# A change to a kernel

A Trainium2 kernel in raw Bass. Each change is traced through the code before it is run; then its result is given, and at the end why.

## The inputs

From the reference program:

~~~python
D_MODEL = 1024
BATCH = 1
SEQ = 1024
DEPTH = 1
D_MIX = D_MODEL
GLA_HEADS = 4
GLA_DV = D_MIX // 2 // GLA_HEADS
GLA_DK = GLA_DV // 2
GLA_RANK = 16
GLA_GATE_TAU = 16.0
GLA_CHUNK = 64
SWA_HEADS = 8
SWA_KV_HEADS = 2
SWA_HEAD_DIM = D_MIX // 2 // SWA_HEADS
SWA_WINDOW = 128
N_EXPERTS = 32
TOP_K = 4
D_FF = D_MODEL
SWIGLU_LIMIT = 7.0
SWIGLU_ALPHA = 1.702
MOE_BLOCK = 128
NORM_EPS = 1e-5
SPLIT_SIZES = (
    GLA_HEADS * GLA_DK,
    GLA_HEADS * GLA_DK,
    GLA_HEADS * GLA_DV,
    GLA_HEADS * GLA_DV,
    GLA_RANK,
    SWA_HEADS * SWA_HEAD_DIM,
    SWA_KV_HEADS * SWA_HEAD_DIM,
    SWA_KV_HEADS * SWA_HEAD_DIM,
)
D_IN = sum(SPLIT_SIZES)
D_CAT = GLA_HEADS * GLA_DV + SWA_HEADS * SWA_HEAD_DIM
kernel_name = "hymba_gla_swa_sink_moe"
_drawn_inputs = setup_inputs
def setup_inputs(seed: int = 0) -> dict:
    key = jax.random.key(seed)
    ks = jax.random.split(key, 20)
    f32 = jnp.float32
    def nrm(k, shape, scale):
        return jax.random.normal(k, shape, f32) * scale
    Ly = DEPTH
    return {
        "x": nrm(ks[0], (BATCH, SEQ, D_MODEL), 1.0),
        "norm1_g": 1.0 + nrm(ks[1], (Ly, D_MODEL), 0.02),
        "w_in": nrm(ks[2], (Ly, D_MODEL, D_IN), D_MODEL ** -0.5),
        "w_alpha_up": nrm(ks[3], (Ly, GLA_RANK, GLA_HEADS * GLA_DK), GLA_RANK ** -0.5),
        "b_alpha": nrm(ks[4], (Ly, GLA_HEADS * GLA_DK), 0.1) + 2.0,
        "gla_norm_g": 1.0 + nrm(ks[5], (Ly, GLA_DV), 0.02),
        "swa_sinks": nrm(ks[6], (Ly, SWA_HEADS), 0.5),
        "swa_norm_g": 1.0 + nrm(ks[7], (Ly, SWA_HEAD_DIM), 0.02),
        "w_out": nrm(ks[8], (Ly, D_CAT, D_MODEL), D_CAT ** -0.5),
        "norm2_g": 1.0 + nrm(ks[9], (Ly, D_MODEL), 0.02),
        "w_router": nrm(ks[10], (Ly, D_MODEL, N_EXPERTS), D_MODEL ** -0.5),
        "b_router": nrm(ks[11], (Ly, N_EXPERTS), 0.01),
        "w_glu": nrm(ks[12], (Ly, N_EXPERTS, D_MODEL, D_FF), D_MODEL ** -0.5),
        "b_glu": nrm(ks[13], (Ly, N_EXPERTS, D_FF), 0.01),
        "w_lin": nrm(ks[14], (Ly, N_EXPERTS, D_MODEL, D_FF), D_MODEL ** -0.5),
        "b_lin": nrm(ks[15], (Ly, N_EXPERTS, D_FF), 0.01),
        "w_down": nrm(ks[16], (Ly, N_EXPERTS, D_FF, D_MODEL), D_FF ** -0.5),
        "b_down": nrm(ks[17], (Ly, N_EXPERTS, D_MODEL), 0.01),
        "final_g": 1.0 + nrm(ks[18], (D_MODEL,), 0.02),
    }
def setup_inputs(seed=0):
    import zlib
    import numpy as np
    out = dict(_drawn_inputs(seed))
    spreads = {}
    factors = {'swa_sinks': 8.0, 'b_glu': 8.0, 'b_lin': 22.288, 'b_down': 8.0, 'final_g': 8.439}
    for name, (base, spread) in spreads.items():
        noise = np.random.default_rng([zlib.crc32(name.encode()), seed]).standard_normal(out[name].shape)
        drawn = base * np.exp(spread * noise) if base else spread * noise
        out[name] = __import__('jax').numpy.asarray(drawn.astype(out[name].dtype))
    for name, factor in factors.items():
        out[name] = (out[name] * factor).astype(out[name].dtype)
    return out
~~~

## The kernel

This version passes the check below. Parts that the changes do not touch are left out, as marked.

~~~python
from contextlib import ExitStack
import concourse.bass as bass
from concourse import mybir
F32, F32R = mybir.dt.float32, mybir.dt.float32r
I32, U32 = mybir.dt.int32, mybir.dt.uint32
ALU, ACT = mybir.AluOpType, mybir.ActivationFunctionType
AX_X = mybir.AxisListType.X
P = 128
SEQ, D = 1024, 1024
TILES = SEQ // P
KT = D // P
EPS = 1e-5
GLA_HEADS, GLA_DK, GLA_DV, RANK, CHUNK, TAU = 4, 64, 128, 16, 64, 16.0
PAIRS = GLA_HEADS // 2
CHUNKS = SEQ // CHUNK
SWA_HEADS, KV_HEADS, DH, WINDOW = 8, 2, 64, 128
# ... lines 17 to 25 left out
EXPERTS, TOP_K, DFF, LIMIT, ALPHA = 32, 4, 1024, 7.0, 1.702
GROUP_ROWS = 2 * P
MAX_GROUPS = (TOP_K * SEQ + EXPERTS * (GROUP_ROWS - 1)) // GROUP_ROWS
GROUPS = MAX_GROUPS + 1
BLOCKS = 2 * GROUPS
SPARE = TOP_K * SEQ
def project(nc, x, norm1_g, w_in, ident, qaT, kaT, va, ra, qbT, kbT, vbz):
    HALF = KT // 2
    SLOTS = 4
    units = [
# ... lines 36 to 41 left out
    with ExitStack() as ctx:
        def sb(name, shape, dt=F32):
            return ctx.enter_context(nc.sbuf_tensor(name, shape, dt))
        def sem(name):
            return ctx.enter_context(nc.semaphore(name))
        uTh, uTl = sb("uTh", [P, KT, SEQ], F32R), sb("uTl", [P, KT, SEQ], F32R)
        raw = sb("w_in_raw", [P, SLOTS, HALF, 256])
        wh, wl = sb("w_in_hi", [P, SLOTS, HALF, 256], F32R), sb("w_in_lo", [P, SLOTS, HALF, 256], F32R)
# ... lines 50 to 57 left out
        g1_loaded, eps_set, w_loaded = sem("g1_loaded"), sem("eps1_set"), [sem(f"w_in_loaded{i}") for i in range(SLOTS)]
        summed, rooted, inverted, normed = sem("x_summed"), sem("x_rooted"), sem("x_inverted"), sem("x_normed_s")
        uT_turned, uT_hi, uT_lo = sem("uT_turned"), sem("uT_hi"), sem("uT_lo")
        w_hi, w_lo, unit_done = sem("w_in_hi_s"), sem("w_in_lo_s"), sem("unit_done")
# ... lines 62 to 77 left out
        with nc.Block() as block:
# ... lines 79 to 104 left out
            def _(act):
# ... lines 106 to 117 left out
                def split(h):
                    act.wait_ge(w_loaded[h % SLOTS], arrived(h))
                    if h >= SLOTS:
                        act.wait_ge(unit_done, (h - SLOTS) // 2 + 1)
                    n = width(h // 2)
                    nc.scalar.activation(wh[:, h % SLOTS, :, 0:n], raw[:, h % SLOTS, :, 0:n], ACT.Copy).then_inc(w_hi, 1)
# ... lines 124 to 134 left out
            def _(dve):
# ... lines 136 to 151 left out
                def split(h):
                    dve.wait_ge(w_hi, h + 1)
                    n = width(h // 2)
                    nc.vector.tensor_tensor(wl[:, h % SLOTS, :, 0:n], raw[:, h % SLOTS, :, 0:n],
                                            wh[:, h % SLOTS, :, 0:n].bitcast(F32), ALU.subtract).then_inc(w_lo, 1)
# ... lines 157 to 167 left out
            def _(pe):
# ... lines 169 to 178 left out
                for n, (u, c, at, _, wide) in enumerate(outs):
# ... lines 180 to 185 left out
                    for k in range(KT):
                        slot, kk = (2 * u + k // HALF) % SLOTS, k % HALF
# ... lines 188 to 200 left out
def gla(nc, w_alpha_up, b_alpha, ident, qaT, kaT, va, vbz, cat):
    with ExitStack() as ctx:
        def sb(name, shape, dt=F32):
            return ctx.enter_context(nc.sbuf_tensor(name, shape, dt))
        def sem(name):
            return ctx.enter_context(nc.semaphore(name))
        zT = sb("zT", [RANK, SEQ])
        w_up, b_up = sb("w_alpha", [RANK, PAIRS * P]), sb("b_alpha", [P, PAIRS])
        soft, gate, cum = (sb(n, [P, PAIRS, SEQ]) for n in ("softplus", "log_gate", "log_gate_sum"))
# ... lines 210 to 391 left out
def swa(nc, swa_sinks, ident, qbT, kbT, vbz, cat):
    units = [(n, g) for n in range(TILES) for g in range(KV_HEADS)]
    with ExitStack() as ctx:
        def sb(name, shape, dt=F32):
            return ctx.enter_context(nc.sbuf_tensor(name, shape, dt))
        def sem(name):
            return ctx.enter_context(nc.semaphore(name))
# ... lines 399 to 538 left out
def mix_out(nc, x, w_out, gla_norm_g, swa_norm_g, norm2_g, w_router, b_router, ident, ra, cat, logits, h_rows, hn_rows):
    GG = GLA_HEADS + SWA_HEADS
    with ExitStack() as ctx:
        def sb(name, shape, dt=F32):
            return ctx.enter_context(nc.sbuf_tensor(name, shape, dt))
        def sem(name):
            return ctx.enter_context(nc.semaphore(name))
        raw = sb("w_out_raw", [P, 2, D])
        wh, wl = sb("w_out_hi", [P, KT, D], F32R), sb("w_out_lo", [P, KT, D], F32R)
# ... lines 548 to 562 left out
        w_loaded, w_hi, w_lo = [sem(f"w_out_loaded{i}") for i in range(2)], sem("w_out_hi_s"), sem("w_out_lo_s")
# ... lines 564 to 573 left out
        with nc.Block() as block:
# ... lines 575 to 604 left out
            def _(act):
# ... lines 606 to 610 left out
                for k in range(KT):
                    act.wait_ge(w_loaded[k % 2], 16 * (k // 2 + 1))
                    nc.scalar.activation(wh[:, k, :], raw[:, k % 2, :], ACT.Copy).then_inc(w_hi, 1)
# ... lines 614 to 622 left out
                def turn(t):
                    for half in range(2):
# ... lines 625 to 627 left out
                        nc.scalar.activation(cTh[:, half * 4:half * 4 + 4, :], ps_t[half][:].rearrange("p (k n) -> p k n", k=4),
                                             ACT.Copy).then_inc(t_hi, 1)
                root(0)
                turn(0)
                for t in range(TILES):
# ... lines 633 to 641 left out
                    nc.scalar.activation(rms2[:, t:t + 1], ss2[:, t:t + 1], ACT.Sqrt, bias=eps[:], scale=1.0 / D).then_inc(h_rooted, 1)
                    for half in range(2):
# ... lines 644 to 648 left out
                        nc.scalar.activation(hnT[:, half * 4:half * 4 + 4, :], ps_t[half][:].rearrange("p (k n) -> p k n", k=4),
                                             ACT.Copy).then_inc(hnT_done, 1)
            @block.vector
            def _(dve):
                nc.vector.memset(eps[:], EPS).then_inc(eps_set, 1)
                dve.wait_ge(gains_loaded, 16 * GG)
                for k in range(KT):
                    dve.wait_ge(w_hi, k + 1)
                    nc.vector.tensor_tensor(wl[:, k, :], raw[:, k % 2, :], wh[:, k, :].bitcast(F32), ALU.subtract).then_inc(w_lo, 1)
                def norm(t):
# ... lines 659 to 662 left out
                    nc.vector.reduce_sum(ss[:, GLA_HEADS:GG], sq[:, 512:D].rearrange("p (h v) -> p h v", v=DH), AX_X).then_inc(grouped, 1)
# ... lines 664 to 670 left out
                    nc.vector.tensor_tensor(a, a, rstd[:, 0:GLA_HEADS].unsqueeze(2).to_broadcast([P, GLA_HEADS, GLA_DV]), ALU.mult).then_inc(scaled, 1)
                    nc.vector.tensor_tensor(b, b, rstd[:, GLA_HEADS:GG].unsqueeze(2).to_broadcast([P, SWA_HEADS, DH]), ALU.mult).then_inc(scaled, 1)
# ... lines 673 to 677 left out
                def turn(t):
                    for half in range(2):
                        dve.wait_ge(t_hi, 2 * t + half + 1)
                        nc.vector.tensor_tensor(cTl[:, half * 4:half * 4 + 4, :], ps_t[half][:].rearrange("p (k n) -> p k n", k=4),
                                                cTh[:, half * 4:half * 4 + 4, :].bitcast(F32), ALU.subtract).then_inc(t_lo, 1)
# ... lines 683 to 686 left out
                for t in range(TILES):
# ... lines 688 to 703 left out
                    nc.vector.tensor_tensor(logits[:, t, :], ps_l[:, 0:EXPERTS], b_r[:], ALU.add).then_inc(logit_done, 1)
            @block.tensor
            def _(pe):
# ... lines 707 to 718 left out
                for t in range(TILES):
# ... lines 720 to 722 left out
                    for k in range(KT):
                        if t == 0:
                            pe.wait_ge(w_lo, k + 1)
# ... lines 726 to 735 left out
                    for half in range(2):
                        if t + 1 < TILES:
                            pe.wait_ge(t_lo, 2 * (t + 1) + half + 1)
                        for k in range(4):
                            c = (half * 4 + k) * P
                            last = nc.tensor.transpose(ps_t[half][:, k * P:(k + 1) * P], hn[:, c:c + P], ident[:])
                        last.then_inc(hn_turned, 1)
                    pe.wait_ge(hnT_done, 2 * t + 2)
                    if t:
                        pe.wait_ge(logit_done, t)
# ... lines 746 to 752 stand in the diff
            return ctx.enter_context(nc.sbuf_tensor(name, shape, dt))
        def sem(name):
            return ctx.enter_context(nc.semaphore(name))
        best, where, where_f = sb("best", [P, T, 8]), sb("where", [P, T, 8], U32), sb("where_f", [P, T, 8])
# ... lines 757 to 763 left out
        before = sb("tiles_before", [P, T + 1, E])
# ... lines 765 to 772 left out
        ps_c = ctx.enter_context(nc.psum_tensor("count_ps", [P, 512], F32))
        ps_tok = ctx.enter_context(nc.psum_tensor("token_ps", [P, 512], F32))
        step, made, made0 = sem("dve_step"), sem("consts_made"), sem("ones_made")
        masked, prefixed = sem("routed_s"), sem("prefixed")
        gates_in, gates_exp = sem("gates_in"), sem("gates_exp")
        hot_ready, hot_used, tokens_ready = sem("hot_ready"), sem("hot_used"), sem("tokens_ready")
# ... lines 779 to 784 stand in the diff
                                        pattern=[[1, P]], channel_multiplier=-1).then_inc(made, 1)
                pairs_plus_1, spare_plus_1 = pair_iota[:], spare_iota[:]
                for ap, pattern, mult in ((e_iota[:], [[0, T], [1, E]], 0), (row_iota[:], [[1, P]], 0), (pairs_plus_1, [[1, TOP_K], [TOP_K * P, T]], TOP_K),
                                          (g_iota[:], [[1, GROUPS], [0, E]], 0), (spare_plus_1, [[0, GROUPS], [P, 2]], 1)):
                    base = 1 if ap is pairs_plus_1 else SPARE + 1 if ap is spare_plus_1 else 0
                    nc.gpsimd.iota(ap, pattern=pattern, base=base, channel_multiplier=mult, allow_small_or_imprecise_dtypes=True).then_inc(made, 1)
# ... lines 791 to 795 left out
            def _(dve):
                count = [0]
                def then(ins):
                    count[0] += 1
                    ins.then_inc(step, 1)
                    dve.wait_ge(step, count[0])
                v = nc.vector
                for t in range(T):
                    v.max(best[:, t, :], logits[:, t, :]).then_inc(step, 1)
                count[0] += T
                dve.wait_ge(step, count[0])
                for t in range(T):
                    v.max_index(where[:, t, :], best[:, t, :], logits[:, t, :]).then_inc(step, 1)
                count[0] += T
                dve.wait_ge(step, count[0])
                v.tensor_tensor(shifted[:], best[:, :, 0:TOP_K], best[:, :, 0:1].to_broadcast([P, T, TOP_K]), ALU.subtract).then_inc(gates_in, 1)
                then(v.tensor_copy(where_f[:], where[:]))
                dve.wait_ge(made, 6)
                for k in range(TOP_K):
                    v.tensor_tensor(hot[:, k], e_iota[:], where_f[:, :, k:k + 1].to_broadcast([P, T, E]), ALU.is_equal).then_inc(step, 1)
                count[0] += TOP_K
                dve.wait_ge(step, count[0])
# ... lines 818 to 839 left out
                for k in range(TOP_K):
                    v.tensor_tensor(tmp[:, k], hot[:, k], place[:], ALU.mult).then_inc(step, 1)
                count[0] += TOP_K
                dve.wait_ge(step, count[0])
# ... lines 844 to 878 left out
            def _(pe):
                pe.wait_ge(masked, 1)
                pe.wait_ge(made, 1)
                rows = mask[:].rearrange("p t e -> p (t e)")
                nc.tensor.matmul(ps_p[:, 0:T * E], below[:], rows, start=True, stop=True).then_inc(prefixed, 1)
                nc.tensor.matmul(ps_c[:, 0:T * E], ones[:], rows, start=True, stop=True).then_inc(prefixed, 1)
                for n in range(TOP_K * T):
                    pe.wait_ge(hot_ready, 2 * n + 2)
                    mm = nc.tensor.matmul(ps_tok[:, 0:BLOCKS], J[:, n % 4, :], R[:, n % 4, :], start=(n == 0), stop=(n == TOP_K * T - 1))
# ... lines 888 to 904 stand in the diff
        hTh, hTl = sb("hidT_hi", [P, 2, KT, P], F32R), sb("hidT_lo", [P, 2, KT, P], F32R)
        glu, sig, lin = sb("glu", [P, 2, DFF]), sb("glu_sigmoid", [P, 2, 512]), sb("lin", [P, 2, 512])
        hid = sb("hidden", [P, 2, DFF])
        y = sb("y", [P, 2, D])
# ... lines 909 to 930 stand in the diff
            return eng.value_load(last_group[0:1, 0:1], min_val=TOP_K * SEQ // GROUP_ROWS - 1, max_val=MAX_GROUPS - 1) + 1
        def expert_at(eng, s):
            return eng.value_load(group_expert[0:1, bass.ds(s, 1)], min_val=0, max_val=EXPERTS - 1)
# ... lines 934 to 1010 stand in the diff
                        act.wait_ge(swished, 2 * s + c)
                    nc.scalar.activation(sig[:, 0:nb], glu[:, 0:nb, c * 512:c * 512 + 512], ACT.Sigmoid, scale=ALPHA).then_inc(sig_done, 1)
                def piece(n, to, j, q):
# ... lines 1014 to 1031 stand in the diff
                    P0 = 4 if first else 8 * s
# ... lines 1033 to 1039 stand in the diff
                            if i in (2, 3):
                                piece(P0 + i - 2, hTh, 0, i - 2)
                            if i in (4, 5):
                                pieces2(P0 + i - 2, hTh, second_last, i - 4)
                            if i in (8, 9):
                                piece(P0 + i - 4, xTh, 0, i - 8)
                            if i in (10, 11):
                                pieces2(P0 + i - 4, xTh, second_next, i - 10)
# ... lines 1048 to 1054 stand in the diff
                        for q in (0, 1):
                            pieces2(P0 + 2 + q, xTh, second_next, q)
# ... lines 1057 to 1059 left out
                second = second_at(act, 0)
                for q in (0, 1):
# ... lines 1062 to 1080 stand in the diff
            @block.vector
# ... lines 1082 to 1104 stand in the diff
                    g = glu[:, 0:nb, c * 512:c * 512 + 512]
# ... lines 1106 to 1112 stand in the diff
                def swish(s, c, nb):
                    g = glu[:, 0:nb, c * 512:c * 512 + 512]
                    dve.wait_ge(sig_done, 2 * s + c + 1)
                    v.tensor_tensor(g, g, sig[:, 0:nb], ALU.mult).then_inc(swished, 1)
                def take_lin(s, c, bank, nb, done, units):
                    dve.wait_ge(half_done, done)
                    if not isinstance(s, int) or c:
                        dve.wait_ge(hid_done, 2 * s + c)
                    v.tensor_tensor(lin[:, 0:nb], ps_u[bank][:, 0:nb], rows_of(bias_l, c, nb), ALU.add).then_inc(unit_taken, 1)
                    dve.wait_ge(unit_taken, units + 1)
# ... lines 1123 to 1125 left out
                    v.scalar_tensor_tensor(out=hid[:, 0:nb, c * 512:c * 512 + 512], in0=lin[:, 0:nb], scalar=1.0,
                                           in1=glu[:, 0:nb, c * 512:c * 512 + 512], op0=ALU.add, op1=ALU.mult).then_inc(hid_done, 1)
# ... lines 1128 to 1138 stand in the diff
                    P0 = 4 if first else 8 * s
                    def bank(n):
                        return n % BANKS if first else unit_bank(n)
                    def evacuate(i):
                        if i in (2, 4):
                            for_blocks(dve, second, lambda nb: take_glu(s, i // 2 - 1, bank(i // 2 - 1), nb, base + i, 4 * s + i // 2 - 1))
# ... lines 1145 to 1150 left out
                    for i in range(UP if first else TURN):
                        if not first:
                            if i in (2, 3):
                                piece(P0 + i - 2, hTh, hTl, 0, i - 2)
                            if i in (4, 5):
                                pieces2(P0 + i - 2, hTh, hTl, second_last, i - 4)
                            if i in (8, 9):
                                piece(P0 + i - 4, xTh, xTl, 0, i - 8)
# ... lines 1159 to 1165 stand in the diff
                        for q in (0, 1):
                            pieces2(P0 + 2 + q, xTh, xTl, second_next, q)
                    evacuate(UP if first else TURN)
                second = second_at(dve, 0)
                for q in (0, 1):
# ... lines 1171 to 1178 stand in the diff
                last = second_at(dve, count - 1)
                for q in (0, 1):
# ... lines 1181 to 1187 stand in the diff
            def _(pe):
                count = groups_of(pe)
                def piece(n, of, j, q, guard=True):
                    if guard:
                        pe.wait_ge(piece_lo, n - 1)
                    for k in range(4):
                        c = (4 * q + k) * P
# ... lines 1195 to 1205 stand in the diff
                            k = 4 * k_half + kk
                            out = ps_u[bank][:, j]
                            nc.tensor.matmul(out, stat_hi[:, j, k, :], wh[:, slot, kk, :], start=(k == 0), stop=False)
                            nc.tensor.matmul(out, stat_hi[:, j, k, :], wl[:, slot, kk, :], start=False, stop=False)
# ... lines 1210 to 1216 stand in the diff
                    P0 = 4 if first else 8 * s
                    for i in range(UP if first else TURN):
                        if not first:
# ... lines 1220 to 1225 left out
                            if i == 8:
                                for j in (0, 1):
                                    pe.wait_ge(rows_loaded[j], 16 * (s + 2))
# ... lines 1229 to 1234 left out
                        if i % 2 == 0:
                            if unit >= 3:
                                pe.wait_ge(unit_taken, 4 * s + unit - 2)
                            elif not first:
# ... lines 1239 to 1241 left out
                                    pe.wait_ge(y_done, 2 * s + unit - 2)
                        if i == 0:
# ... lines 1244 to 1250 stand in the diff
                        for j in (0, 1):
                            pe.wait_ge(rows_loaded[j], 32)
                        for q in (0, 1):
                            piece(P0 + q, rows, 0, q)
                        for q in (0, 1):
                            pieces2(P0 + 2 + q, rows, second_next, q)
                second = second_at(pe, 0)
                for j in (0, 1):
                    pe.wait_ge(rows_loaded[j], 16)
# ... lines 1260 to 1273 left out
                for i in range(TURN - UP):
                    if i == 0:
# ... lines 1276 to 1282 stand in the diff
        def sb(name, shape, dt=F32):
            return ctx.enter_context(nc.sbuf_tensor(name, shape, dt))
        def sem(name):
            return ctx.enter_context(nc.semaphore(name))
# ... lines 1287 to 1296 left out
        with nc.Block() as block:
            @block.sync
            def _(sp):
                sp.dma_start(gf[:], final_g.partition_broadcast(P)).then_inc(g_loaded, 16)
                for t in range(TILES + 1):
                    if t < TILES:
                        if t >= BUFS:
                            sp.wait_ge(normed, t - BUFS + 1)
                        sp.dma_start(yt[:, t % BUFS], y_t[t]).then_inc(y_loaded[t % BUFS], 16)
                        sp.dma_start(ht[:, t % BUFS], h_t[t]).then_inc(h_loaded[t % BUFS], 16)
                    if t:
                        sp.wait_ge(normed, t)
                        sp.dma_start(o_t[t - 1], ot[:, (t - 1) % 2]).then_inc(stored[(t - 1) % 2], 16)
                for i in (0, 1):
                    sp.wait_ge(stored[i], 16 * (TILES // 2))
# ... lines 1312 to 1332 left out
            def _(act):
                act.wait_ge(eps_set, 1)
                for t in range(TILES):
# ... lines 1336 to 1338 left out
                    nc.scalar.activation(rms[:, t:t + 1], ss[:, t:t + 1], ACT.Sqrt, bias=eps[:], scale=1.0 / D).then_inc(rooted, 1)
def make_ident(nc, ctx):
    ident = ctx.enter_context(nc.sbuf_tensor("ident", [P, P], F32))
    zeroed, done = (ctx.enter_context(nc.semaphore(n)) for n in ("ident_zeroed", "ident_done"))
    with nc.Block() as block:
        @block.gpsimd
        def _(pool):
            nc.gpsimd.memset(ident[:], 0.0).then_inc(zeroed, 1)
            pool.wait_ge(zeroed, 1)
            nc.gpsimd.affine_select(out=ident[:], in_=ident[:], compare_op=ALU.not_equal, fill=1.0, base=0,
                                    pattern=[[-1, P]], channel_multiplier=1).then_inc(done, 1)
            pool.wait_ge(done, 1)
    return ident
# ... lines 1352 to 1360 stand in the diff
        group_expert, group_second, last_group = keep("group_expert", [1, GROUPS], I32), keep("group_second", [1, GROUPS], I32), keep("last_group", [1, 1], I32)
        with ExitStack() as mixer:
            def sb(name, shape, dt=F32):
                return mixer.enter_context(nc.sbuf_tensor(name, shape, dt))
            ra = sb("ra", [P, TILES, 512])
            with ExitStack() as attention:
                def at(name, shape):
                    return attention.enter_context(nc.sbuf_tensor(name, shape, F32, side="right"))
                qaT, kaT, va = at("qaT", [P, PAIRS, SEQ]), at("kaT", [P, PAIRS, SEQ]), at("va", [P, TILES, 512])
                qbT, kbT, vbz = at("qbT", [P, 4, SEQ]), at("kbT", [P, 1, SEQ]), at("vbz", [P, TILES, VZ])
                project(nc, x[0], norm1_g[0], w_in[0], ident, qaT, kaT, va, ra, qbT, kbT, vbz)
                cat = sb("cat", [P, TILES, D])
# ... lines 1373 to 1381 stand in the diff
def kernel(**inputs):
    import numpy as np
# ... lines 1384 to 1395 left out
~~~

## The check

Each version is built for the chip and then run in the instruction-level simulator with its race detector on. The run must end, and the outputs must be finite and agree with the reference within bounds. A version can fail by a data race, a semaphore race, a deadlock, NaN or inf, wrong values, a read of memory that it has not written, or a refusal by the build. The simulator fills memory that was never written with NaN and refuses most reads of bytes that still belong to an earlier tile.

## Change 1, to the kernel above

~~~diff
--- before.py
+++ after.py
@@ -746,7 +746,7 @@
                     for k in range(KT):
                         mm = nc.tensor.matmul(ps_l[:, 0:EXPERTS], hnT[:, k, :], w_r[:, k, :], start=(k == 0), stop=(k == KT - 1))
                     mm.then_inc(logit_ready, 1)
-def dispatch(nc, logits, gate, token_of, pair_of, group_expert, group_second, last_group):
+def dispatch(nc, logits, gate, token_of, pair_of, group_expert, group_second, last_group, first_sem):
     E, T = EXPERTS, TILES
     with ExitStack() as ctx:
         def sb(name, shape, dt=F32):
@@ -779,6 +779,7 @@
         with nc.Block() as block:
             @block.gpsimd
             def _(pool):
+                pool.sem_clear(range(first_sem, step.num))
                 nc.gpsimd.memset(ones[:], 1.0).then_inc(made0, 1)
                 pool.wait_ge(made0, 1)
                 nc.gpsimd.affine_select(out=below[:], in_=ones[:], compare_op=ALU.is_gt, fill=0.0, base=0,
@@ -888,17 +889,18 @@
                     mm.then_inc(hot_used, 1)
                 pe.wait_ge(hot_used, TOP_K * T)
                 pe.sem_inc(tokens_ready, 1)
-def experts(nc, hn_rows, w_glu, b_glu, w_lin, b_lin, w_down, b_down, ident, token_of, group_expert, group_second, last_group, pair_of, y_rows):
-    SLOTS = 4
+def experts(nc, hn_rows, w_glu, b_glu, w_lin, b_lin, w_down, b_down, ident, token_of, group_expert, group_second, last_group, pair_of, y_rows, unused):
+    RAW, SLOTS = 6, 4
     LEAD = SLOTS - 1
     UP, TURN = 8, 12
+    POOL_HALVES = (7, 11)
     BANKS = 3
     with ExitStack() as ctx:
         def sb(name, shape, dt=F32):
             return ctx.enter_context(nc.sbuf_tensor(name, shape, dt))
         def sem(name):
             return ctx.enter_context(nc.semaphore(name))
-        raw = sb("w_raw", [P, SLOTS, 4, 512])
+        raw = sb("w_raw", [P, RAW, 4, 512])
         wh, wl = sb("w_hi", [P, SLOTS, 4, 512], F32R), sb("w_lo", [P, SLOTS, 4, 512], F32R)
         rows = sb("group_rows", [P, 2, D])
         xTh, xTl = sb("xT_hi", [P, 2, KT, P], F32R), sb("xT_lo", [P, 2, KT, P], F32R)
@@ -909,22 +911,36 @@
         bias_g, bias_l, bias_d = sb("glu_bias", [P, DFF]), sb("lin_bias", [P, DFF]), sb("down_bias", [P, D])
         ps_t = [ctx.enter_context(nc.psum_tensor(f"piece_ps{i}", [P, 512], F32)) for i in range(2)]
         ps_u = [ctx.enter_context(nc.psum_tensor(f"unit_ps{i}", [P, 2, 512], F32)) for i in range(BANKS)]
-        w_loaded = [sem(f"w_loaded{i}") for i in range(SLOTS)]
-        w_hi, w_lo, half_done = sem("w_hi_s"), sem("w_lo_s"), sem("half_done")
+        w_loaded = [sem(f"w_loaded{i}") for i in range(RAW)]
+        w_hi, w_lo, w_lo_pool, half_done = sem("w_hi_s"), sem("w_lo_s"), sem("w_lo_pool_s"), sem("half_done")
+        up_spread, down_spread, zeroed = sem("up_bias_spread"), sem("down_bias_spread"), sem("y_zeroed")
         unit_taken = sem("unit_taken")
         rows_loaded = [sem(f"rows_loaded{i}") for i in range(2)]
         turned, piece_hi, piece_lo = sem("piece_turned"), sem("piece_hi"), sem("piece_lo")
         up_bias_loaded, down_bias_loaded = sem("up_bias_loaded"), sem("down_bias_loaded")
         clipped, sig_done, swished = sem("glu_clipped"), sem("glu_sig_done"), sem("glu_swished")
         lin_clipped, hid_done = sem("lin_clipped"), sem("hid_done")
-        act_ended, gather_begun = sem("act_ended"), sem("gather_begun")
+        act_ended, pool_waited = sem("act_ended"), sem("pool_waited")
         y_done, y_stored = sem("y_done"), sem("y_stored")
         y_free = sem("y_free")
         mats = [m.rearrange("e (k p) n -> e p k n", p=P) for m in (w_glu, w_lin, w_down)]
         def halves_before(s):
             return TURN * s - (TURN - UP)
-        def units_before(s):
-            return 6 * s - 2
+        def in_turn(n, first):
+            return n + TURN - UP if first else n
+        def raw_slot(n, first):
+            return (in_turn(n, first) + 2) % RAW
+        def loads_to(n, s, first):
+            return n // RAW + 1 if first else 2 * s - 1 + (n + 8) // RAW
+        def by_pool(n, first):
+            return in_turn(n, first) % TURN in POOL_HALVES
+        def wait_lo(eng, n, s, first):
+            m = in_turn(n, first)
+            pool_done = m // TURN * 2 + sum(m % TURN >= h for h in POOL_HALVES)
+            if by_pool(n, first):
+                eng.wait_ge(w_lo_pool, pool_done if first else 2 * s + pool_done)
+            else:
+                eng.wait_ge(w_lo, m - pool_done + 1 - (4 if first else 0) if first else 10 * s - 4 + m - pool_done + 1)
         def unit_bank(n):
             return (n - 2) % BANKS
         def groups_of(eng):
@@ -934,77 +950,117 @@
         def second_at(eng, s):
             return eng.value_load(group_second[0:1, bass.ds(s, 1)], min_val=0, max_val=1)
         def for_blocks(eng, second, emit):
-            with eng.If(second == 1):
+            with eng.If(second == 0):
+                emit(1)
+            with eng.Else():
                 emit(2)
-            with eng.Else():
-                emit(1)
         with nc.Block() as block:
             @block.sync
             def _(sp):
                 count = groups_of(sp)
-                def load(matrix, expert, column_half, k_half, slot, before):
-                    if before is not None:
-                        sp.wait_ge(w_lo, before)
+                def load(n, s, first, matrix, expert):
+                    slot, column_half, k_half = raw_slot(n, first), n // 2 % 2, n % 2
+                    if not first or n >= RAW:
+                        wait_lo(sp, n - RAW, s, first)
                     sp.dma_start(raw[:, slot], mats[matrix][bass.ds(expert, 1), :, k_half * 4:k_half * 4 + 4, column_half * 512:column_half * 512 + 512]
                                  .rearrange("e p k n -> p (e k) n")).then_inc(w_loaded[slot], 16)
-                def load_up(s, base):
+                def load_up(s, first):
                     expert = expert_at(sp, s)
-                    for i in range(UP):
-                        free = base + i - SLOTS + 1
-                        load(i // 4, expert, i // 2 % 2, i % 2, i % SLOTS, free if not isinstance(free, int) or free > 0 else None)
-                def load_down(s, base):
-                    expert = expert_at(sp, s)
-                    for i in range(TURN - UP):
-                        load(2, expert, i // 2, i % 2, i % SLOTS, base + i - SLOTS + 1)
-                load_up(0, 0)
+                    for n in range(UP):
+                        load(n, s, first, n // 4, expert)
+                load_up(0, True)
                 with sp.Fori(1, count) as s:
-                    load_up(s, halves_before(s))
-                    load_down(s - 1, halves_before(s) + UP)
-                load_down(count - 1, halves_before(count))
+                    load_up(s, False)
+                    expert = expert_at(sp, s - 1)
+                    for n in range(UP, TURN):
+                        load(n, s, False, 2, expert)
+                expert = expert_at(sp, count - 1)
+                for n in range(TURN - UP):
+                    load(n, count, False, 2, expert)
             @block.gpsimd
             def _(pool):
                 count = groups_of(pool)
+                indices, index_ready = sb("row_tokens", [P, 2], U32), sem("index_ready")
+                places, place_ready = sb("row_pairs", [P, 2], U32), sem("place_ready")
                 def gather(s):
+                    second = second_at(pool, s)
+                    nc.gpsimd.tensor_copy(indices[:], token_of[:, bass.ds(s * 2, 2)]).then_inc(index_ready, 1)
+                    pool.wait_ge(index_ready, s + 1)
+                    pool.sem_inc(pool_waited, 1)
                     def fetch(j):
                         pool.indirect_dma_start(rows[:, j, :], None, hn_rows, bass.IndirectOffsetOnAxis(ap=indices[:, j:j + 1], axis=0)
                                                 ).then_inc(rows_loaded[j], 16)
-                    nc.gpsimd.tensor_copy(indices[:], token_of[:, bass.ds(s * 2, 2)]).then_inc(index_ready, 1)
-                    pool.wait_ge(index_ready, s + 1)
-                    pool.sem_inc(gather_begun, 1)
                     fetch(0)
-                    fetch(1)
+                    with pool.If(second == 0):
+                        pool.dma_start(rows[0:1, 1, :], hn_rows[0:1, :]).then_inc(rows_loaded[1], 16)
+                    with pool.Else():
+                        fetch(1)
                 def store(s):
+                    second = second_at(pool, s)
                     nc.gpsimd.tensor_copy(places[:], pair_of[:, bass.ds(s * 2, 2)]).then_inc(place_ready, 1)
                     pool.wait_ge(place_ready, s + 1)
                     pool.wait_ge(y_done, 2 * s + 4)
-                    pool.sem_inc(gather_begun, 1)
-                    for j in (0, 1):
+                    pool.sem_inc(pool_waited, 1)
+                    def send(j):
                         pool.indirect_dma_start(y_rows, bass.IndirectOffsetOnAxis(ap=places[:, j:j + 1], axis=0), y[:, j, :], None
                                                 ).then_inc(y_stored, 16)
-                    pool.wait_ge(y_stored, 32 * (s + 1))
-                    pool.sem_inc(y_free, 1)
-                places, place_ready, y_zeroed = sb("row_pairs", [P, 2], U32), sem("place_ready"), sem("y_zeroed")
-                nc.gpsimd.memset(y[:], 0.0).then_inc(y_zeroed, 1)
-                pool.wait_ge(y_zeroed, 1)
-                indices, index_ready = sb("row_tokens", [P, 2], U32), sem("index_ready")
-                pool.sem_inc(y_free, 1)
+                    send(0)
+                    with pool.If(second == 0):
+                        pool.dma_start(unused[0:1], y[0:1, 1, :]).then_inc(y_stored, 16)
+                    with pool.Else():
+                        send(1)
+                def split(n, s, first):
+                    base = 0 if first else halves_before(s)
+                    pool.wait_ge(w_hi, base + n + 1)
+                    if not first or n >= SLOTS:
+                        pool.wait_ge(half_done, base + n - SLOTS + 1)
+                    nc.gpsimd.tensor_tensor(wl[:, n % SLOTS], raw[:, raw_slot(n, first)], wh[:, n % SLOTS].bitcast(F32), ALU.subtract
+                                            ).then_inc(w_lo_pool, 1)
+                def spread_up(s):
+                    pool.wait_ge(up_bias_loaded, 32 * (s + 1))
+                    pool.sem_inc(pool_waited, 1)
+                    nc.gpsimd.partition_broadcast(bias_g[:], bias_g[0:1, :]).then_inc(up_spread, 1)
+                    nc.gpsimd.partition_broadcast(bias_l[:], bias_l[0:1, :]).then_inc(up_spread, 1)
+                def spread_down(s):
+                    pool.wait_ge(down_bias_loaded, 16 * (s + 1))
+                    pool.sem_inc(pool_waited, 1)
+                    nc.gpsimd.partition_broadcast(bias_d[:], bias_d[0:1, :]).then_inc(down_spread, 1)
+                nc.gpsimd.memset(y[:], 0.0).then_inc(zeroed, 1)
+                pool.wait_ge(zeroed, 1)
+                for j in (0, 1):
+                    pool.dma_start(unused[j:j + 1], y[0:1, 1, :]).then_inc(y_stored, 16)
                 gather(0)
+                spread_up(0)
+                split(POOL_HALVES[0] - TURN + UP, 0, True)
                 pool.wait_ge(turned, 4)
                 gather(1)
+                split(POOL_HALVES[1] - TURN + UP, 0, True)
+                spread_up(1)
                 with pool.Fori(1, count) as s:
                     pool.wait_ge(turned, 8 * s)
                     gather(s + 1)
+                    spread_down(s - 1)
+                    split(POOL_HALVES[0], s, False)
+                    pool.wait_ge(y_stored, 32 * s)
+                    pool.sem_inc(y_free, 1)
+                    split(POOL_HALVES[1], s, False)
+                    spread_up(s + 1)
                     store(s - 1)
+                spread_down(count - 1)
+                pool.wait_ge(y_stored, 32 * count)
+                pool.sem_inc(y_free, 1)
                 store(count - 1)
+                pool.wait_ge(y_stored, 32 * (count + 1))
             @block.scalar
             def _(act):
                 count = groups_of(act)
-                def split(n, base, offset):
-                    slot = n % SLOTS
-                    act.wait_ge(w_loaded[slot], (base // SLOTS if isinstance(base, int) else offset) * 16 + 16 * (n // SLOTS + 1))
-                    if not isinstance(base, int) or base + n >= SLOTS:
-                        act.wait_ge(half_done, base + n - SLOTS + 1)
-                    nc.scalar.activation(wh[:, slot], raw[:, slot], ACT.Copy).then_inc(w_hi, 1)
+                def split(n, s, first):
+                    act.wait_ge(w_loaded[raw_slot(n, first)], 16 * loads_to(n, s, first))
+                    if not first:
+                        act.wait_ge(half_done, halves_before(s) + n - SLOTS + 1)
+                    elif n >= SLOTS:
+                        act.wait_ge(half_done, n - SLOTS + 1)
+                    nc.scalar.activation(wh[:, n % SLOTS], raw[:, raw_slot(n, first)], ACT.Copy).then_inc(w_hi, 1)
                 def sigmoid(s, c, nb, turns):
                     act.wait_ge(clipped, 2 * s + c + 1)
                     if turns or c:
@@ -1014,18 +1070,16 @@
                     act.wait_ge(turned, n + 1)
                     nc.scalar.activation(to[:, j, 4 * q:4 * q + 4, :], ps_t[q][:].rearrange("p (k n) -> p k n", k=4), ACT.Copy).then_inc(piece_hi, 1)
                 def pieces2(n, to, second, q):
-                    with act.If(second == 1):
-                        piece(n, to, 1, q)
-                    with act.Else():
+                    with act.If(second == 0):
                         act.wait_ge(piece_hi, n)
                         act.sem_inc(piece_hi, 1)
+                    with act.Else():
+                        piece(n, to, 1, q)
                 def load_up_bias(s):
                     expert = expert_at(act, s)
                     for to, of in ((bias_g, b_glu), (bias_l, b_lin)):
-                        act.dma_start(to[:], of[bass.ds(expert, 1), :].to_broadcast([P, DFF])).then_inc(up_bias_loaded, 16)
+                        act.dma_start(to[0:1, :], of[bass.ds(expert, 1), :]).then_inc(up_bias_loaded, 16)
                 def turn(s, first):
-                    base = 0 if first else halves_before(s)
-                    offset = None if first else 3 * s - 1
                     second, second_next = second_at(act, s), second_at(act, s + 1)
                     if not first:
                         second_last, last_expert = second_at(act, s - 1), expert_at(act, s - 1)
@@ -1033,7 +1087,7 @@
                     for i in range(UP if first else TURN):
                         if i == 1 and not first:
                             act.wait_ge(y_done, 2 * s)
-                            act.dma_start(bias_d[:], b_down[bass.ds(last_expert, 1), :].to_broadcast([P, D])).then_inc(down_bias_loaded, 16)
+                            act.dma_start(bias_d[0:1, :], b_down[bass.ds(last_expert, 1), :]).then_inc(down_bias_loaded, 16)
                         if i in (3, 5):
                             for_blocks(act, second, lambda nb: sigmoid(s, (i - 3) // 2, nb, not first))
                         if not first:
@@ -1048,7 +1102,7 @@
                         if i == 9:
                             act.wait_ge(hid_done, 2 * s + 2)
                             load_up_bias(s + 1)
-                        split(i + LEAD, base, offset)
+                        split(i + LEAD, s, first)
                     if first:
                         for q in (0, 1):
                             piece(P0 + q, xTh, 0, q)
@@ -1062,19 +1116,19 @@
                     piece(q, xTh, 0, q)
                 for q in (0, 1):
                     pieces2(2 + q, xTh, second, q)
-                for h in range(LEAD):
-                    split(h, 0, None)
+                for n in range(LEAD):
+                    split(n, 0, True)
                 turn(0, True)
                 with act.Fori(1, count) as s:
                     turn(s, False)
                 last, expert = second_at(act, count - 1), expert_at(act, count - 1)
                 act.wait_ge(y_done, 2 * count)
-                act.dma_start(bias_d[:], b_down[bass.ds(expert, 1), :].to_broadcast([P, D])).then_inc(down_bias_loaded, 16)
+                act.dma_start(bias_d[0:1, :], b_down[bass.ds(expert, 1), :]).then_inc(down_bias_loaded, 16)
                 for q in (0, 1):
                     piece(8 * count + q, hTh, 0, q)
                 for q in (0, 1):
                     pieces2(8 * count + 2 + q, hTh, last, q)
-                split(LEAD, halves_before(count), 3 * count - 1)
+                split(LEAD, count, False)
                 act.wait_ge(up_bias_loaded, 32 * (count + 1))
                 act.wait_ge(down_bias_loaded, 16 * count)
                 act.sem_inc(act_ended, 1)
@@ -1082,23 +1136,25 @@
             def _(dve):
                 count = groups_of(dve)
                 v = nc.vector
-                def split(n, base):
-                    slot = n % SLOTS
+                def split(n, s, first):
+                    if by_pool(n, first):
+                        return
+                    base = 0 if first else halves_before(s)
                     dve.wait_ge(w_hi, base + n + 1)
-                    if not isinstance(base, int) or base + n >= SLOTS:
+                    if not first or n >= SLOTS:
                         dve.wait_ge(half_done, base + n - SLOTS + 1)
-                    v.tensor_tensor(wl[:, slot], raw[:, slot], wh[:, slot].bitcast(F32), ALU.subtract).then_inc(w_lo, 1)
+                    v.tensor_tensor(wl[:, n % SLOTS], raw[:, raw_slot(n, first)], wh[:, n % SLOTS].bitcast(F32), ALU.subtract).then_inc(w_lo, 1)
                 dve.sem_inc(y_done, 2)
                 def piece(n, to_hi, to, j, q):
                     dve.wait_ge(piece_hi, n + 1)
                     v.tensor_tensor(to[:, j, 4 * q:4 * q + 4, :], ps_t[q][:].rearrange("p (k n) -> p k n", k=4),
                                     to_hi[:, j, 4 * q:4 * q + 4, :].bitcast(F32), ALU.subtract).then_inc(piece_lo, 1)
                 def pieces2(n, to_hi, to, second, q):
-                    with dve.If(second == 1):
-                        piece(n, to_hi, to, 1, q)
-                    with dve.Else():
+                    with dve.If(second == 0):
                         dve.wait_ge(piece_lo, n)
                         dve.sem_inc(piece_lo, 1)
+                    with dve.Else():
+                        piece(n, to_hi, to, 1, q)
                 def rows_of(bias, c, nb):
                     return bias[:, c * 512:c * 512 + 512].unsqueeze(1).to_broadcast([P, nb, 512])
                 def take_glu(s, c, bank, nb, done, units):
@@ -1106,7 +1162,7 @@
                     dve.wait_ge(half_done, done)
                     if not isinstance(s, int):
                         dve.wait_ge(hid_done, 2 * s)
-                    dve.wait_ge(up_bias_loaded, 32 * (s + 1))
+                    dve.wait_ge(up_spread, 2 * (s + 1))
                     v.tensor_tensor(g, ps_u[bank][:, 0:nb], rows_of(bias_g, c, nb), ALU.add).then_inc(unit_taken, 1)
                     dve.wait_ge(unit_taken, units + 1)
                     v.tensor_scalar(g, g, LIMIT, None, ALU.min).then_inc(clipped, 1)
@@ -1128,11 +1184,10 @@
                 def take_down(s, c, bank, nb, done):
                     dve.wait_ge(y_free, s + 1)
                     dve.wait_ge(half_done, done)
-                    dve.wait_ge(down_bias_loaded, 16 * (s + 1))
+                    dve.wait_ge(down_spread, s + 1)
                     v.tensor_tensor(y[:, 0:nb, c * 512:c * 512 + 512], ps_u[bank][:, 0:nb], rows_of(bias_d, c, nb), ALU.add).then_inc(y_done, 1)
                 def turn(s, first):
                     base = 0 if first else halves_before(s)
-                    units = 0 if first else units_before(s)
                     second, second_next = second_at(dve, s), second_at(dve, s + 1)
                     if not first:
                         second_last = second_at(dve, s - 1)
@@ -1159,7 +1214,7 @@
                             if i in (10, 11):
                                 pieces2(P0 + i - 4, xTh, xTl, second_next, i - 10)
                         evacuate(i)
-                        split(i + LEAD, base)
+                        split(i + LEAD, s, first)
                     if first:
                         for q in (0, 1):
                             piece(P0 + q, xTh, xTl, 0, q)
@@ -1171,8 +1226,8 @@
                     piece(q, xTh, xTl, 0, q)
                 for q in (0, 1):
                     pieces2(2 + q, xTh, xTl, second, q)
-                for h in range(LEAD):
-                    split(h, 0)
+                for n in range(LEAD):
+                    split(n, 0, True)
                 turn(0, True)
                 with dve.Fori(1, count) as s:
                     turn(s, False)
@@ -1181,7 +1236,7 @@
                     piece(8 * count + q, hTh, hTl, 0, q)
                 for q in (0, 1):
                     pieces2(8 * count + 2 + q, hTh, hTl, last, q)
-                split(LEAD, halves_before(count))
+                split(LEAD, count, False)
                 for c in (0, 1):
                     for_blocks(dve, last, lambda nb: take_down(count - 1, c, unit_bank(c), nb, halves_before(count) + 2 * c + 2))
             @block.tensor
@@ -1195,11 +1250,11 @@
                         last = nc.tensor.transpose(ps_t[q][:, k * P:(k + 1) * P], of[:, j, c:c + P], ident[:])
                     last.then_inc(turned, 1)
                 def pieces2(n, of, second, q):
-                    with pe.If(second == 1):
-                        piece(n, of, 1, q)
-                    with pe.Else():
+                    with pe.If(second == 0):
                         pe.wait_ge(turned, n)
                         pe.sem_inc(turned, 1)
+                    with pe.Else():
+                        piece(n, of, 1, q)
                 def half(stat_hi, stat_lo, slot, k_half, bank, nb):
                     for j in range(nb):
                         for kk in range(4):
@@ -1210,7 +1265,6 @@
                             last = nc.tensor.matmul(out, stat_lo[:, j, k, :], wh[:, slot, kk, :], start=False, stop=(k == KT - 1))
                     last.then_inc(half_done, 1)
                 def turn(s, first):
-                    base = 0 if first else halves_before(s)
                     second, second_next = second_at(pe, s), second_at(pe, s + 1)
                     if not first:
                         second_last = second_at(pe, s - 1)
@@ -1244,7 +1298,7 @@
                             pe.wait_ge(piece_lo, 4 if first else 8 * s)
                         if i == UP:
                             pe.wait_ge(piece_lo, P0 + 4)
-                        pe.wait_ge(w_lo, base + i + 1)
+                        wait_lo(pe, i, s, first)
                         operands = (xTh, xTl) if i < UP else (hTh, hTl)
                         for_blocks(pe, second if i < UP else second_last, lambda nb: half(*operands, i % SLOTS, i % 2, bank, nb))
                     if first:
@@ -1276,7 +1330,7 @@
                         pe.wait_ge(unit_taken, 4 * count)
                     if i == 2:
                         pe.wait_ge(y_done, 2 * count - 1)
-                    pe.wait_ge(w_lo, halves_before(count) + i + 1)
+                    wait_lo(pe, i, count, False)
                     for_blocks(pe, last, lambda nb: half(hTh, hTl, i % SLOTS, i % 2, unit_bank(i // 2), nb))
 def combine(nc, h_rows, y_rows, final_g, gate, out):
     with ExitStack() as ctx:
@@ -1352,9 +1406,11 @@
 def build(nc, x, norm1_g, w_in, w_alpha_up, b_alpha, gla_norm_g, swa_sinks, swa_norm_g, w_out, norm2_g, w_router, b_router,
           w_glu, b_glu, w_lin, b_lin, w_down, b_down, final_g, out):
     h_rows, hn_rows, y_rows = (nc.dram_tensor(n, [r, D], F32).ap() for n, r in (("h_rows", SEQ), ("hn_rows", SEQ), ("y_rows", SPARE + GROUP_ROWS)))
+    unused = nc.dram_tensor("unused_rows", [2, D], F32).ap()
     with ExitStack() as whole:
         def keep(name, shape, dt=F32):
             return whole.enter_context(nc.sbuf_tensor(name, shape, dt))
+        first_sem = whole.enter_context(nc.semaphore("before_the_stages")).num + 1
         ident = make_ident(nc, whole)
         logits, gate = keep("logits", [P, TILES, EXPERTS]), keep("gate", [P, TILES, TOP_K])
         token_of, pair_of = keep("token_of", [P, BLOCKS], U32), keep("pair_of", [P, BLOCKS], U32)
@@ -1373,9 +1429,9 @@
                 gla(nc, w_alpha_up[0], b_alpha[0], ident, qaT, kaT, va, vbz, cat)
                 swa(nc, swa_sinks[0], ident, qbT, kbT, vbz, cat)
             mix_out(nc, x[0], w_out[0], gla_norm_g[0], swa_norm_g[0], norm2_g[0], w_router[0], b_router[0], ident, ra, cat, logits, h_rows, hn_rows)
-        dispatch(nc, logits, gate, token_of, pair_of, group_expert, group_second, last_group)
+        dispatch(nc, logits, gate, token_of, pair_of, group_expert, group_second, last_group, first_sem)
         experts(nc, hn_rows, w_glu[0], b_glu[0], w_lin[0], b_lin[0], w_down[0], b_down[0], ident, token_of, group_expert, group_second,
-                last_group, pair_of, y_rows)
+                last_group, pair_of, y_rows, unused)
         combine(nc, h_rows, y_rows, final_g, gate, out[0])
 _INS = ["x", "norm1_g", "w_in", "w_alpha_up", "b_alpha", "gla_norm_g", "swa_sinks", "swa_norm_g", "w_out", "norm2_g", "w_router",
         "b_router", "w_glu", "b_glu", "w_lin", "b_lin", "w_down", "b_down", "final_g"]
~~~

### Trace

**Step 1. Inventory, in diff order.**
- `dispatch` takes `first_sem`. Its Pool stream opens with `pool.sem_clear(range(first_sem, step.num))`.
- `experts`: `RAW = 6` raw weight slots, `POOL_HALVES = (7, 11)`, `unused` argument. `raw` grows to `[P, 6, 4, 512]`.
- New semaphores: two more `w_loaded` (now six), `w_lo_pool`, `up_spread`, `down_spread`; `zeroed` and `pool_waited` stand in for the old `y_zeroed` and `gather_begun`. Helpers: `in_turn`, `raw_slot`, `loads_to`, `by_pool`, `wait_lo`. `units_before` goes.
- `for_blocks` and every `pieces2` test `second == 0` first.
- SP: `load` is indexed by half, turn and `first`.
- Pool: the second gather and store are conditional, with one-row dummy DMAs. It also takes `split`, `spread_up` and `spread_down`, and `y_free` moves.
- ACT: biases load into row 0 only, and `split` has new indices.
- DVE: skips Pool's halves and waits `up_spread`, `down_spread`.
- PE: `wait_lo` replaces the `w_lo` waits.
- `build`: DRAM `unused_rows`, marker semaphore `before_the_stages`.

**Step 2. The clear.** Could it erase a live count? `first_sem` is the marker's number plus one, so the range begins at the two ident semaphores and ends before `step`. The ident waits end inside `make_ident`. Project, gla, swa and mix_out close their contexts before `dispatch` opens. SBUF is already reused between those blocks, which needs a block boundary that orders all engines. The later blocks `experts` and `combine` could receive cleared numbers; they begin after the dispatch block. Only a dispatch semaphore numbered below `step` would be hit. The allocator's order is not printed, and the Trainium skill does not say. This stays a residual risk.

**Step 3. Space.** In KiB: raw 48, wh and wl 64, rows 8, xT pair 16, hT pair 16, glu 8, sig and lin 8, hid 8, y 8, biases 12. That is 196. The kept tensors add ident 512 B, logits 1024, gate 128, token and pair 768, and small integers about 400, with 16 for indices and places. The total is near 199 KiB. The Trainium skill's SBUF page gives about 208 KiB usable, so 9 KiB remain.

**Step 4. Raw slots.** Global half number is `12s-4+n`; modulo 6 that is `n+2`, as in `raw_slot`. For the first turn, `(n+4+2)%6 = n%6`. Load count: `(12s-4+n)//6+1 = 2s-1+(n+8)//6`, matching `loads_to`. For s=1, n=0 it gives 2, and global half 8 is the second load in slot 2. Final turn, n=3: `2count-1+1 = 2count`, and the global number `12count-1` gives `2count-1+1`. It agrees.

**Step 5. Who makes each low half?** First turn: in_turn is 4..14, so Pool has n=3 and n=7. Halves 8, 9, 10 are turn 1's 0..2 and belong to DVE. In a later turn Pool has 7 and 11, and n=12..14 fall to DVE. The final turn uses only 0..3, all DVE. Pool calls `split(3)`, `split(7)` in front and 7 and 11 per trip, so no half is missed or doubled.

**Step 6. Do the counts in `wait_lo` name the right increment?** DVE makes `10s-4` before turn s, and Pool makes 2s.
- First: n=0 gives 1; n=4 gives 8-1+1-4 = 4 (halves 0,1,2,4); n=8 gives 7.
- SP, n=0: m=-6, pool_done=-2, wait `10s-7`. Turn s-1 through half 6 is `10(s-1)-4+7 = 10s-7`.
- n=1: m=-5, pool_done=-1, wait `2s-1`, Pool's half 7 of turn s-1. n=5: m=-1, wait 2s.
Each load waits for the last reader of its slot. That subtraction waited `w_hi`, so ACT's read is covered too.

**Step 7. Load addressing.** Down halves n=8..11 give column halves 0,0,1,1 and k halves 0,1,0,1. The final n=0..3 gives the same, with matrix 2. The up loads use `n//4` for 0 or 1. All equal the old indices.

**Step 8. wh and wl slots on Pool.** `halves_before(s)` is a multiple of 4, so `n % SLOTS` is the global slot. Pool waits `half_done` at `base+n-3`, meaning half n-4 is consumed. ACT rewrites that wh slot only for n+4, after PE finished half n, and PE waited `w_lo_pool`. Operands are all SBUF, so the ban on PSUM for GpSimd is not touched.

**Step 9. Biases.** Does the row-0 load collide with the broadcast? `spread_up(s)` waits `32*(s+1)`, both DMAs whole. DVE waits `up_spread` at `2*(s+1)`, both broadcasts. The next load follows `hid_done`, which follows DVE's reads. Loads number count+1 per the final wait; spreads are 0, 1, then s+1 up to count, the same number. Where load 0 and load 1 are issued is left out. For down, the load waits `y_done` 2s, which is the initial 2 plus 2(s-1). DVE then waits `down_spread` at s for group s-1. `partition_broadcast` writes its own source row inside one instruction, with the same value. No second instruction is involved.

**Step 10. Conditional gather.** With `second == 0` only row 0 of `rows[:,1]` is written, while PE's `pieces2` transposes nothing there and `half` runs with nb=1. `rows_loaded[1]` gets its 16 either way. `gather(s+1)` waits `turned` 8s, by which PE has read the earlier rows and waited both loads, so `indices` is free as well. The last gather reads group_second at count ≤ 47 of 48 entries.

**Step 11. Stores and y.** The initial two DMAs read memset y, after `zeroed`, and give `y_stored` 32. Trip 1 waits 32 and then raises `y_free` to 1, which take_down(0) needs. Trip s: prior total is 32+32(s-1) = 32s. After the loop `y_free` becomes count, which take_down(count-1) waits for. `store(s-1)` waits `y_done` 2s+2 and rewrites `places` only after the 32s wait. `unused[0:1]` is rewritten only after all earlier stores landed. Skipped second blocks target spare rows; nothing printed uses them.

**Step 12. Can Pool's new order lock?** Trip s: gather(s+1) needs turned 8s from the previous turn. spread_down needs ACT's i=1 DMA. split 7 needs half_done base+4 and w_hi base+8, which ACT reaches at i=4. PE meets y-dependent waits only at i≥8, and DVE needs y_free at i=10. `y_free` stands after split 7 and needs only old stores. split 11 needs halves 0..7. spread_up(s+1) follows ACT's i=9 load, which needs hid_done 2s+2, produced from up halves. Store needs the last take_down, which waits on PE's half 11 and so on split 11, already issued. The first part works too: split 3 needs w_hi 4 at ACT's i=0, fed by rows and load 0. gather(1) then precedes PE's closing xT pieces, and spread_up(1) comes after both. No cycle appears. At the end, spread_down(count-1), y_free, store follow the same order.

**Step 13. Removed names.** DVE keeps `base` for evacuate. ACT and PE lose it, and `units` goes; printed uses take neither. Some lines there are left out.

**Step 14. Weighing.** No fault follows from the printed lines. The riskiest new access is SP's reload of `raw` behind two producers; `wait_lo(sp, n - RAW, s, first)` closes it with exact counts. What remains is the clear's range against unseen numbering, and the builder's acceptance of the new Pool operations. The forecast is a pass.

Verdict before the run: it passes the check (chance of passing: 77 in 100).

### Result

The version passed the check.

## Why change 1 passed

A near version failed with a data race:

~~~text
RaceCondition: Single-core race (core 0)
WRITE(unused_row) without proper synchronization with prior op WRITE(unused_row) that updates y_stored to 16, but this WRITE only waited on y_stored >= 0. Both are SDMA packets (numbered per (queue, engine) ring, over the whole run, in the order their producers registered them): prior is packets on SWDGE queue 0 (qPoolDynamic) engines 0,1,2,3,4,5,6,7,8,9,10,11,12,13,14,15 (#49 on engine 0); current is packets on SWDGE queue 0 (qPoolDynamic) engines 0,1,2,3,4,5,6,7,8,9,10,11,12,13,14,15 (#50 on engine 0): same ring (engine 0), but no packet from #49 up to (not including) #50 carries DMB or WB,  [cut]
[cut]
~~~

From that version to this one (the hunks that bear on the fault; 3 others are left out):

~~~diff
--- before.py
+++ after.py
@@ -1006,5 +1007,5 @@
                     send(0)
                     with pool.If(second == 0):
-                        pool.dma_start(unused, y[0:1, 1, :]).then_inc(y_stored, 16)
+                        pool.dma_start(unused[0:1], y[0:1, 1, :]).then_inc(y_stored, 16)
                     with pool.Else():
                         send(1)
@@ -1028,5 +1029,5 @@
                 pool.wait_ge(zeroed, 1)
                 for j in (0, 1):
-                    pool.dma_start(unused, y[0:1, 1, :]).then_inc(y_stored, 16)
+                    pool.dma_start(unused[j:j + 1], y[0:1, 1, :]).then_inc(y_stored, 16)
                 gather(0)
                 spread_up(0)
@@ -1406,8 +1407,9 @@
           w_glu, b_glu, w_lin, b_lin, w_down, b_down, final_g, out):
     h_rows, hn_rows, y_rows = (nc.dram_tensor(n, [r, D], F32).ap() for n, r in (("h_rows", SEQ), ("hn_rows", SEQ), ("y_rows", SPARE + GROUP_ROWS)))
-    unused = nc.dram_tensor("unused_row", [1, D], F32).ap()
+    unused = nc.dram_tensor("unused_rows", [2, D], F32).ap()
     with ExitStack() as whole:
         def keep(name, shape, dt=F32):
             return whole.enter_context(nc.sbuf_tensor(name, shape, dt))
+        first_sem = whole.enter_context(nc.semaphore("before_the_stages")).num + 1
         ident = make_ident(nc, whole)
         logits, gate = keep("logits", [P, TILES, EXPERTS]), keep("gate", [P, TILES, TOP_K])
~~~

The easiest place to break is Pool's start. Before any gather it issues two dummy DMAs that prime `y_stored` to 32, with no wait between them. In the near version both wrote the single row `unused_row`. The message says so: the later WRITE waited only on `y_stored >= 0`, while the earlier one updates it to 16, and packets #49 and #50 share a ring with no barrier between them. In this version `unused[j:j + 1]` over `"unused_rows", [2, D]` gives each DMA its own row, so nothing needs ordering. Both read `y`, which `zeroed` protects.

The later dummy, `unused[0:1]` in `store`, reuses row 0. In trip s it follows `pool.wait_ge(y_stored, 32 * s)`. By then 32 + 32(s-1) = 32s increments have been issued, so the wait is met only when all of them have landed. The last store follows `32 * count` in the same way.

The rule comes from the message, and the Trainium skill's DMA page agrees: two DMAs through the same engine and queue that write the same bytes are not ordered by the queue; a wait on the completion semaphore orders them. On a chip (not run) both initial writes would carry the same zeros. The new `sem_clear` also went through. The message does not concern it.

The trace in hindsight. The forecast was right. Step 11 decided it: it recounted `y_stored` and covered the later reuse of row 0. It did not ask whether the two initial writes overlap, which is the near version's fault, so that risk was left unclosed. One false statement is in step 12: "PE meets y-dependent waits only at i≥8". The printed `pe.wait_ge(y_done, 2 * s + unit - 2)` stands under the `elif` of `if unit >= 3`, so with unit = i // 2 (assignment left out) it falls at i below 6. It asks for at most 2s, already supplied by the initial 2 plus 2(s-1), so no cycle arises. Step 2's allocator order was unseen, and the pass settles it for the simulator. Step 12's DVE timing at i=10 rested on left-out lines.

To carry over. When dummy DMAs stand in to keep a semaphore count, check their destination bytes as well as the count: two writes with nothing that orders them in between need separate bytes, such as separate rows, and any later reuse of the same bytes must be ordered after the earlier write, here by a wait for the full total.
